# A change to a kernel

A Trainium2 kernel in raw Bass. Each change is traced through the code before it is run; then its result is given, and at the end why.

## The inputs

From the reference program:

~~~python
D_MODEL = 1024
BATCH = 1
SEQ = 256
DEPTH = 2
DEC_BATCH = 8
DEC_SEQ = 4
PAST_LEN = 1024
PAGE_SIZE = 128
N_AB = (DEPTH + 1) // 2
N_C = DEPTH // 2
MLA_HEADS = 8
Q_LORA = 384
KV_LORA = 256
NOPE_DIM = 64
ROPE_DIM = 32
QK_DIM = NOPE_DIM + ROPE_DIM
V_DIM = 64
ROPE_THETA = 10000.0
Q_BLOCK = 128
GLA_HEADS = 4
GLA_DK = 128
GLA_DV = 128
GLA_GATE_RANK = 16
GLA_TAU = 16.0
GLA_CHUNK = 64
S5_GROUP = 16
S5_GROUPS = D_MODEL // S5_GROUP
S5_STATE = 64
DT_MIN = 0.001
DT_MAX = 0.1
D_FF = 4 * D_MODEL
PLE_DIM = 256
EPS = 1e-6
IN_SPLITS = (Q_LORA, KV_LORA, ROPE_DIM, GLA_HEADS * GLA_DK, GLA_HEADS * GLA_DK,
             GLA_HEADS * GLA_DV, GLA_GATE_RANK, GLA_HEADS * GLA_DV)
IN_AB = sum(IN_SPLITS)
MIX_AB = MLA_HEADS * V_DIM + GLA_HEADS * GLA_DV
kernel_name = 'mla_gla_s5_hybrid_step'
~~~

The reference program's inputs, by name, type and shape:

~~~text
x_prompt: float32 [1, 256, 1024]
x_sample: float32 [8, 4, 1024]
cache_ckv: float32 [1, 80, 128, 256]
cache_kpe: float32 [1, 80, 128, 32]
state_gla: float32 [1, 8, 4, 128, 128]
state_s5_re: float32 [1, 8, 64, 64]
state_s5_im: float32 [1, 8, 64, 64]
page_table: int32 [8, 8]
p_prompt: float32 [2, 1, 256, 256]
p_sample: float32 [2, 8, 4, 256]
g_norm_ab: float32 [1, 1024]
w_in_ab: float32 [1, 1024, 2736]
g_qlat: float32 [1, 384]
w_uq: float32 [1, 384, 768]
g_kvlat: float32 [1, 256]
w_ukv: float32 [1, 256, 1024]
g_qh: float32 [1, 96]
g_kh: float32 [1, 96]
w_gla_a2: float32 [1, 16, 512]
b_gla_a: float32 [1, 512]
g_gla_o: float32 [1, 128]
w_out_ab: float32 [1, 1024, 1024]
g_norm_c: float32 [1, 1024]
s5_a_re: float32 [1, 64, 64]
s5_a_im: float32 [1, 64, 64]
s5_log_dt: float32 [1, 64]
s5_b_re: float32 [1, 64, 64, 16]
s5_b_im: float32 [1, 64, 64, 16]
s5_c_re: float32 [1, 64, 16, 64]
s5_c_im: float32 [1, 64, 16, 64]
s5_d: float32 [1, 1024]
w_glu: float32 [1, 1024, 2048]
g_norm_mlp: float32 [2, 1024]
w_up: float32 [2, 1024, 4096]
w_down: float32 [2, 4096, 1024]
g_norm_ple: float32 [2, 1024]
w_ple_gate: float32 [2, 1024, 1024]
w_ple_proj: float32 [2, 256, 1024]
~~~

## The kernel

This version passes the check below. Parts that the changes do not touch are left out, as marked.

~~~python
from contextlib import ExitStack
import numpy as np
# ... lines 3 to 8 stand in the diff
AX = mybir.AxisListType
P = 128
D, DB = 1024, 8
TP, NS, TS = 256, 8, 4
TN = NS * TS
T = TP + TN
H, NOPE, ROPE, VD = 8, 64, 32, 64
QK = NOPE + ROPE
QB, KB = 3, 2
# ... lines 18 to 23 left out
FB = 32
SB = 32
# ... lines 26 to 29 left out
RING = 5
UNIT = 2048
NEG = -1e30
UNITS = (["cq01", "cq2kv0", "kv1x"] + ["gq0", "gq1", "gk0", "gk1", "gv0", "gv1", "gr0", "gr1"]
         + [f"out{i}" for i in range(4)]
         + [f"up0_{i}" for i in range(16)] + [f"down0_{i}" for i in range(16)] + ["proj0"] + [f"gate0_{i}" for i in range(4)]
# ... lines 36 to 41 stand in the diff
        out[name] = (at, n)
        at += n
    return out, at
CONST, NCONST = lay([("ident", 128), ("tri", 128), ("tri4", 32), ("causal", 384), ("newmask", 32),
                     ("perm", 128), ("cosN", T), ("sinN", T), ("cosC", 256), ("sinC", 256), ("page4", 4),
                     ("seqmask", 8)])
PARAM, NPARAM = lay([("g_ab", 8), ("g_mlp0", 8), ("g_ple0", 8), ("g_c", 8), ("g_mlp1", 8), ("g_ple1", 8),
                     ("g_qlat", 3), ("g_kvlat", 2), ("g_qh", 1), ("g_kh", 1), ("g_kpe", 1), ("g_o", 1),
                     ("s5_d", 32), ("a_re", 32), ("a_im", 32), ("log_dt", 32)])
AB, NAB = lay([("wuq", QB * H * QK), ("wuk", KB * 512), ("wuv", KB * 512), ("cqn", QB * T), ("ckvn", KB * T),
# ... lines 52 to 54 left out
S5A, NS5 = lay([("Bre", SB * 128), ("Bim", SB * 128), ("Cre", SB * 5 * 32), ("Cim", SB * 5 * 32), ("toep", SB * 128),
                ("a2", FB * T), ("coef", 20 * 32)])
NARENA = max(NAB, NS5)
class Groups:
    def __init__(self):
        self.of = {}
        self.order = {"main": 0, "side": 0}
        self.freed = [0] * 8
    def add(self, name, kind, readers=1):
        n = self.order[kind]
        bank = n % 4 + (4 if kind == "side" else 0)
        self.of[name] = (kind, bank, n + 1, self.freed[bank], readers)
        self.order[kind] += 1
        self.freed[bank] += readers
def plan():
# ... lines 70 to 155 left out
    for L in range(2):
# ... lines 157 to 170 left out
        if L == 0:
# ... lines 172 to 175 left out
        for i in range(8):
            main(("down", L, i))
        side(("ss", 2 + 3 * L))
        for i in range(8):
            main(("proj", L, i))
            main(("gate", L, i), 1)
    return g
def program(nc, ins, outs):
    g = plan()
    ctx = ExitStack()
# ... lines 186 to 204 stand in the diff
            v = buf[:, offset:offset + size]
            if shape:
                keys = list(shape)
                v = v.rearrange("p (" + " ".join(keys) + ") -> p " + " ".join(keys), **{k: shape[k] for k in keys})
            return v
        ab = lambda name, **s: view(arena, *AB[name], **s)
        s5 = lambda name, **s: view(arena, *S5A[name], **s)
        cst = lambda name, **s: view(const, *CONST[name], **s)
        prm = lambda name, **s: view(par, *PARAM[name], **s)
        bc = lambda ap, shape: ap.broadcast_to(shape)
        h3 = view(hT, 0, DB * T, b=DB, t=T)
        n3 = view(nT, 0, DB * T, b=DB, t=T)
        sq3 = view(sq, 0, 4 * T, b=4, t=T)
        o1024, o96, o128, o1 = (ones[:, i * P:(i + 1) * P] for i in range(4))
        p3 = view(pT, 0, 2 * T, b=2, t=T)
        tA = tmp[:, 0:T]
        tB = tmp[:, T:2 * T]
# ... lines 222 to 255 left out
        at = kto
# ... lines 257 to 285 left out
        mix = n3
        Bre, Bim = s5("Bre", s=SB, i=4, c=32), s5("Bim", s=SB, i=4, c=32)
        Cre, Cim = s5("Cre", s=SB, i=5, c=32), s5("Cim", s=SB, i=5, c=32)
        toep = s5("toep", s=SB, i=4, c=32)
        a2 = s5("a2", f=FB, t=T)
        to0, a20, b0 = S5A["toep"][0], S5A["a2"][0], S5A["Bre"][0]
        braw = [view(arena, to0 + 512 * i, 512, s=SB, c=16) for i in range(2)]
# ... lines 293 to 298 stand in the diff
        rt = [view(arena, to + SB * JP * 2 + 1024 * i, 1024) for i in range(2)]
        vs0 = to + 3 * SB * JP
        vs = view(arena, vs0, 512, r=2, s=SB, b=NS)
        fin0 = vs0 + 512
        fin = view(arena, fin0, 64, r=2, s=SB)
        X = view(arena, b0, 2 * SB * 128, r=2, s=SB, j=128)
        x0v = view(pT, 0, 512, r=2, s=SB, b=NS)
        zq = [view(nT, 512 * i, 512, r=2, s=4, j=JP) for i in range(2)]
        zs = [view(nT, 1024 + 512 * i, 512, r=2, s=4, j=JP) for i in range(2)]
# ... lines 308 to 312 left out
        def sems(names):
            return [sem(n) for n in names.split()]
        (const_in, params_in, x_in, w_in, lin_in, p_in0, p_in1, kpe_in, table_in, wukT_in, s5raw_in, x0_in, stack_in,
         unstack_in, out_done) = sems("const_in params_in x_in w_in lin_in p_in0 p_in1 kpe_in table_in wukT_in s5raw_in x0_in "
                                      "stack_in unstack_in out_done")
        main_ready, side_ready, sumsq_step, atto_half, cpage_used = sems("main_ready side_ready sumsq_step atto_half cpage_used")
        dve_step, act_step = sems("dve_step act_step")
        (ones_set, ga_one, qbd_zero, s5_zero, toep_zero, sq_ready, n_ready, cqn_ready, ckvn_ready, kpeg_ready, kpe_squared, kper_ready, qh_ready, kh_ready,
# ... lines 321 to 332 stand in the diff
        page_in = [sem(f"page_in{i}") for i in range(4)]
        table2_in = sem("table2_in")
        cpage_in = [sem(f"cpage_in{i}") for i in range(SLOTS)]
        evacuated = [sem(f"evacuated{i}") for i in range(8)]
        block = ctx.enter_context(nc.Block())
        def result(eng, name):
            kind, bank, n = g.of[name][:3]
            eng.wait_ge(main_ready if kind == "main" else side_ready, n)
            return PS[bank]
        def bank_of(name):
            return evacuated[g.of[name][1]]
        def copied(eng, name, n=None):
            _, bank, _, before, readers = g.of[name]
            eng.wait_ge(evacuated[bank], before + (readers if n is None else n))
        def unit_done(u):
            n = UNITS[u]
            last = {"cq01": "cq1", "cq2kv0": "ckv0", "kv1x": "ga"}.get(n)
            if last is None:
                if n[:2] in ("gq", "gk", "gr"):
                    last = (n[:2], 2 * int(n[2]) + 1)
                elif n[:2] == "gv":
                    last = ("gv", int(n[2]), 2)
                elif n[:3] == "out":
                    last = ("out", 2 * int(n[3:]) + 1)
                elif n[:2] == "up":
                    last = ("up", int(n[2]), 2 * int(n[4:]) + 1)
                elif n[:4] == "down":
                    last = ("down", int(n[4]), int(n[6:]) // 2)
                elif n[:4] == "proj":
                    last = ("proj", int(n[4]), 7)
                elif n[:4] == "gate":
                    last = ("gate", int(n[4]), 2 * int(n[6:]) + 1)
                else:
                    last = ("glu_g", int(n[3:]))
            return g.of[last][2]
        def stack(eng, tokens):
            for i in tokens:
                for q in range(4):
                    eng.dma_start(ustk[32 * i:32 * i + 32].rearrange("p (b q) j -> p b q j", q=4)[:, :, q],
                                  n3[32 * q:32 * q + 32, :, i * J:(i + 1) * J]).then_inc(stack_in, 16)
        def unstack(eng, tokens):
            for i in tokens:
                for q in range(4):
                    eng.dma_start(n3[32 * q:32 * q + 32, :, i * J:(i + 1) * J],
                                  ustk[32 * i:32 * i + 32].rearrange("p (b q) j -> p b q j", q=4)[:, :, q]).then_inc(unstack_in, 16)
        @block.sync
        def _(sp):
# ... lines 380 to 383 left out
            def weights(lo, hi):
                for u in range(lo, hi):
                    if u >= RING:
                        sp.wait_ge(main_ready, unit_done(u - RING))
                    sp.dma_start(ring[u % RING][:, :], ins["stream"][u]).then_inc(unit_in[u % RING], 16)
            def page(n):
                return sp.value_load(table2[0:1, n:n + 1], min_val=0, max_val=POOL - 1)
            def page_pairs(lo, hi):
                for p in range(lo, hi):
                    if p >= 4:
                        sp.wait_ge(side_ready, g.of[("sc", p - 4)][2])
# ... lines 395 to 397 left out
            def value_pages(lo, hi):
                for n in range(lo, hi):
# ... lines 400 to 402 left out
                    if m >= 31:
                        sp.wait_ge(main_ready, g.of["ol0"][2])
                    sp.dma_start(cpages[:, n % SLOTS], ins["ckv"][bass.ds(page(n), 1)].rearrange("o p n -> (o p) n")).then_inc(cpage_in[n % SLOTS], 16)
            first = U["up0_0"] + 1
            weights(0, first)
            sp.wait_ge(table2_in, 16)
            sp.wait_ge(main_ready, g.of["kpss"][2])
# ... lines 410 to 418 left out
            sp.wait_ge(n_ready, 32)
# ... lines 420 to 425 left out
        def _(pool):
# ... lines 427 to 448 left out
            pool.wait_ge(main_ready, g.of[("att", H - 1)][2])
# ... lines 450 to 476 left out
            for i in range(8):
                pool.wait_ge(main_ready, g.of[("down", 0, i)][2])
            step = [0]
            def link(ins):
                step[0] += 1
                ins.then_inc(pool_step, 1)
                pool.wait_ge(pool_step, step[0])
# ... lines 484 to 498 left out
            n, at = 1, 1
            while n < JP:
# ... lines 501 to 509 left out
                at = 1 - at
            link(pool.tensor_copy(mag, bc(cf(4).unsqueeze(2), [P, SB, JP])))
            pool.memset(mag[:, :, 0:1], 0.0).then_inc(rotation_ready, 1)
            pool.wait_ge(main_ready, g.of[("proj", 0, 7)][2])
            pool.dma_start(pT[:, 0:512], ins["x0"]).then_inc(x0_in, 16)
            for i in range(8):
# ... lines 516 to 526 left out
                pool.tensor_copy(fin[:, :, blk], X[:, :, blk, JP]).then_inc(turned_back, 1)
            pool.wait_ge(states_ready, 1)
            pool.wait_ge(x_ready, 8)
            pool.dma_start(outs["s5_p"], arena[:, fin0:fin0 + 64]).then_inc(out_done, 16)
            pool.dma_start(outs["s5_s"], arena[:, vs0:vs0 + 512]).then_inc(out_done, 16)
            pool.dma_start(pT[:, :], ins["p"][1]).then_inc(p_in1, 16)
# ... lines 533 to 536 left out
        def _(pe):
            def bank(name):
                _, b, _, before, _ = g.of[name]
                if before:
                    pe.wait_ge(evacuated[b], before)
                return PS[b]
            def ready(ins, name):
                ins.then_inc(main_ready if g.of[name][0] == "main" else side_ready, 1)
            def unit(name):
                u = U[name]
                pe.wait_ge(unit_in[u % RING], 16 * (u // RING + 1))
                return ring[u % RING]
            def sumsq(k):
                ps = bank(("ss", k))
                for b in range(DB):
                    pe.wait_ge(sq_ready, 8 * k + b + 1)
                    mm = pe.matmul(ps[:, 0:T], o1024, sq3[:, b % 4], start=b == 0, stop=b == DB - 1)
                    if b == DB - 1:
# ... lines 555 to 560 stand in the diff
                for k in range(blocks):
                    if wait:
                        wait(k)
                    mm = pe.matmul(ps[base:base + m, 0:T], wv[:, k, col:col + m], rhs(k), start=first and k == 0, stop=last and k == blocks - 1)
                if last:
                    ready(mm, name)
            nk = lambda k: n3[:, k]
            def norm_wait(k):
                return lambda b: pe.wait_ge(n_ready, 8 * k + b + 1)
            pe.wait_ge(ones_set, 4)
            sumsq(0)
            w = unit("cq01")
            project("cq0", w, 0, P, 256, nk, norm_wait(0))
            project("cq1", w, P, P, 256, nk)
            w = unit("cq2kv0")
# ... lines 576 to 669 left out
            def values(h):
# ... lines 671 to 686 left out
            for q in range(4):
                for k in range(KB):
                    at = (q * KB + k) * 64
# ... lines 690 to 792 left out
            def weighted_values(c):
# ... lines 794 to 802 left out
                for n in range(32 * c, 32 * c + 32):
                    pe.wait_ge(cpage_in[n % SLOTS], 16 * (n // SLOTS + 1))
                    b, kk = n // NPG, n % NPG
                    for k in range(KB):
                        at = P * k + 32 * (b - 4 * c)
                        last = n == 32 * c + 31 and k == KB - 1
# ... lines 809 to 831 left out
            ready(mm, "oa")
            copied(pe, "oa")
            copied(pe, ("atto", 3))
            pe.wait_ge(gmix_ready, GH)
            for u in range(4):
                w = unit(f"out{u}")
                for c in range(2):
# ... lines 839 to 844 stand in the diff
                        project(("up", L, 2 * u + c), w, P * c, P, 256, nk, norm_wait(1 + 3 * L) if u == 0 and c == 0 else None)
                if L == 0:
                    s5_matrices()
                for i in range(8):
                    for half in range(2):
                        w = unit(f"down{L}_{2 * i + half}")
                        if i == 0:
                            for f in range(16 * half, 16 * half + 16):
                                copied(pe, ("up", L, f))
                        project(("down", L, i), w, 0, P, P, lambda k: a2[:, 16 * half + k], blocks=16, first=half == 0, last=half == 1)
            def s5_matrices():
                pe.wait_ge(b_copied, 16)
                pe.wait_ge(c_copied, 20)
                for i in range(8):
                    ps = bank(("G", i))
                    for s in range(4):
                        for n, (bm, cm) in enumerate(((Bre, Cre), (Bim, Cim))):
# ... lines 862 to 864 left out
                    ready(mm, ("G", i))
                for i in range(16):
                    ps = bank(("BT", i))
                    bm = (Bre, Bim)[i % 2]
                    for s in range(4):
                        mm = pe.transpose(ps[:, P * s:P * s + P], bm[:, 4 * (i // 2) + s].rearrange("p i c -> p (i c)"), ident)
# ... lines 871 to 877 stand in the diff
                    if i % 2 == 0:
                        w = unit(f"gate{L}_{i // 2}")
                    project(("gate", L, i), w, P * (i % 2), P, 256, nk, norm_wait(2 + 3 * L) if i == 0 else None)
            mlp(0)
# ... lines 882 to 888 left out
            pe.wait_ge(toep_d, 1)
# ... lines 890 to 897 left out
            def outputs(i):
# ... lines 899 to 902 left out
                pe.wait_ge(x_ready, i + 1)
# ... lines 904 to 908 left out
                ready(mm, ("y5", i))
            for i in range(-3, 8):
                if i + 3 < 8:
                    inputs(2 * i + 6)
# ... lines 913 to 923 stand in the diff
        def _(act):
            step = [0]
            def link(ins):
                step[0] += 1
                ins.then_inc(act_step, 1)
# ... lines 929 to 934 stand in the diff
                        copied(act, ("out", b) if k == 1 else ("down", k // 3, b))
                    else:
                        act.wait_ge(h_gated, 8 * (k - 3) + b + 1)
                    if b >= 4:
                        act.wait_ge(sumsq_step, 7 * k + b - 3)
                    act.activation(sq3[:, b % 4], h3[:, b], ACT.Square).then_inc(sq_ready, 1)
            def rsqrt(out, name, rows=P, scale=1.0):
                ps = result(act, name)
                link(act.activation(out, ps[0:rows, 0:T], ACT.Ln, scale=scale, bias=eps[0:rows, :]))
                act.activation(out, out, ACT.Exp, scale=-0.5).then_inc(bank_of(name), 1)
# ... lines 945 to 948 left out
            squares(0)
# ... lines 950 to 954 left out
            act.activation(kpen[64:96, :], ps[64:96, 0:T], ACT.Copy).then_inc(bank_of("kpe"), 1)
            ps = result(act, "ga")
            act.wait_ge(ga_one, 1)
            act.activation(ga[0:16, :], ps[0:16, 0:T], ACT.Copy).then_inc(bank_of("ga"), 1)
# ... lines 959 to 962 left out
            for i in range(GH):
                ps = result(act, ("gq", i))
                act.activation(gq[:, i], ps[:, 0:T], ACT.Copy, scale=float(GD) ** -0.5).then_inc(bank_of(("gq", i)), 1)
            act.wait_ge(kpe_in, 16 * NS * NPG)
            act.activation(kpesq.rearrange("p g k -> p (g k)"), ab("kpe"), ACT.Square).then_inc(ckpe_squared, 1)
            for i in range(GH):
                ps = result(act, ("gr", i))
                act.activation(gr[:, i], ps[:, 0:T], ACT.Exp, scale=-1.0).then_inc(bank_of(("gr", i)), 1)
# ... lines 971 to 981 left out
            for tt in range(2):
                ps = result(act, ("v", tt))
                act.activation(vtok[:, tt], ps[:, :], ACT.Copy).then_inc(bank_of(("v", tt)), 1)
            ps = result(act, "ctok")
            act.activation(ab("ctok")[0:TN, :], ps[0:TN, 0:256], ACT.Copy).then_inc(bank_of("ctok"), 1)
# ... lines 987 to 997 left out
            for h in range(H):
# ... lines 999 to 1005 left out
                if h >= 2:
                    if h % 2 == 0:
                        act.wait_ge(atto_half, h // 2)
                    else:
                        act.wait_ge(main_ready, g.of[("atto", (h - 2) // 2)][2])
                act.activation(pTt[:, h % 2], ps[:, 0:384], ACT.Copy).then_inc(bank_of(("attT", h)), 1)
            for tt in range(3):
# ... lines 1013 to 1017 left out
                act.activation(lgs[0:m, tt], lgs[0:m, tt], ACT.Ln, bias=1.0).then_inc(softplus_ready, 1)
# ... lines 1019 to 1022 left out
            act.activation(ebl, bT, ACT.Exp, scale=1 / 16).then_inc(decay_ready, 1)
            act.activation(kt, dT, ACT.Exp, scale=-1 / 16).then_inc(decay_ready, 1)
            act.activation(kd, kd, ACT.Exp, scale=1 / 16).then_inc(decay_ready, 1)
            act.wait_ge(decay_ready, 1)
            act.activation(qt, dT, ACT.Exp, scale=1 / 16).then_inc(decay_ready, 1)
            squared_keys(10, 13)
            for h in range(GH):
                ps = result(act, ("ktok", h))
                act.activation(ktok[:, h, 0:TP], ps[:, 0:TP], ACT.Copy).then_inc(bank_of(("ktok", h)), 1)
                act.activation(ktok[0:TN, h, TP:384], ps[0:TN, TP:384], ACT.Copy).then_inc(bank_of(("ktok", h)), 1)
# ... lines 1033 to 1041 left out
            def key_factors(c):
                r = ssq.rearrange("p (k b) h -> p k b h", b=NS)[:, :, 4 * c:4 * c + 4]
                act.wait_ge(ssq_ready, c + 1)
                link(act.activation(r, r, ACT.Ln, scale=1.0 / QK, bias=eps[:, :]))
                act.activation(r, r, ACT.Exp, scale=-0.5).then_inc(kfactor_ready, 1)
            def weights(c):
                copied(act, f"mB{c}")
                act.activation(S[:, :, 4 * c:4 * c + 4], S[:, :, 4 * c:4 * c + 4], ACT.Exp, scale=SCALE).then_inc(p_all, 1)
                new = ab("snew")[0:TN, P * c:P * c + P]
                act.activation(new, new, ACT.Exp, scale=SCALE).then_inc(p_all, 1)
            squared_keys(18, 19)
            key_factors(0)
            squared_keys(19, 22)
            weights(0)
            squared_keys(22, NP)
            key_factors(1)
            weights(1)
# ... lines 1059 to 1071 stand in the diff
            copied(act, "oa")
            act.wait_ge(out_done, 16 * (2 + GH))
            act.activation(cf(0), prm("log_dt"), ACT.Exp).then_inc(s5_exp, 1)
            relu(0, 0)
            relu(0, 1)
            act.wait_ge(s5_angle, 1)
            act.activation(cf(4), cf(1), ACT.Exp).then_inc(s5_sin, 1)
            act.activation(cf(5), cf(2), ACT.Sin).then_inc(s5_sin, 1)
            act.activation(cf(6), cf(2), ACT.Sin, scale=0.5).then_inc(s5_sin, 1)
            table_with_exp_and_ln()
            act.wait_ge(s5_zero, 1)
            for e in range(4):
# ... lines 1084 to 1087 left out
                for r, dst in enumerate((Bre, Bim)):
                    for half in range(2):
                        lo = 64 * half
                        act.activation(dst[lo:lo + 64, :, 3 - e, 16 * half:16 * half + 16], src[r][lo:lo + 64], ACT.Copy).then_inc(b_copied, 1)
            for e in range(5):
# ... lines 1093 to 1096 left out
                for r, dst in enumerate((Cre, Cim)):
                    for half in range(2):
                        lo = 64 * half
                        act.activation(dst[lo:lo + 64, :, e, 16 * half:16 * half + 16], src[r][lo:lo + 64], ACT.Copy,
                                       scale=1.0 if r == 0 else -1.0).then_inc(c_copied, 1)
# ... lines 1102 to 1104 left out
            for i in range(8):
                ps = result(act, ("G", i))
                copied(act, ("G", i), 2)
                for k in (2, 3):
                    act.activation(toep[32 * k:32 * k + 32, 4 * i:4 * i + 4, k:4], ps[0:32, :].rearrange("p (s i c) -> p s i c", s=4, i=4)[:, :, 0:4 - k],
                                   ACT.Copy).then_inc(bank_of(("G", i)), 1)
            for i in range(0, 16, 2):
                ps = result(act, ("BT", i))
                act.activation(Bre[:, 2 * i:2 * i + 4].rearrange("p s i c -> p (s i c)"), ps[:, :], ACT.Copy).then_inc(bank_of(("BT", i)), 1)
# ... lines 1114 to 1118 left out
            act.wait_ge(n_ready, 32)
            stack(act, range(2, 4))
            act.wait_ge(x0_in, 16)
            def sample_inputs(i):
                ps = result(act, ("v5", i))
                act.activation(vs[:, :, 2 * i:2 * i + 2], ps[:, 0:4 * J].rearrange("p (s r j) -> p r s j", s=2, r=2)[:, :, :, JP:J],
                               ACT.Copy).then_inc(bank_of(("v5", i)), 1)
            for i in range(-3, 8):
# ... lines 1127 to 1129 left out
                if i >= 0:
                    act.wait_ge(turned_back, i + 1)
                    act.activation(X[:, :, 4 * i:4 * i + 4, JP:J], x0v[:, :, 4 * i:4 * i + 4], ACT.Copy).then_inc(x_ready, 1)
                    ps = result(act, ("y5", i))
                    act.activation(ustk[:, 4 * i:4 * i + 4], ps[:, 0:4 * J].rearrange("p (s j) -> p s j", s=4), ACT.Gelu_apprx_tanh).then_inc(bank_of(("y5", i)), 1)
            for i in range(8):
# ... lines 1136 to 1149 stand in the diff
            V = nc.vector
            def link(ins):
                step[0] += 1
                ins.then_inc(dve_step, 1)
                dve.wait_ge(dve_step, step[0])
            def norm(k, gain):
                copied(dve, ("ss", k))
                for b in range(DB):
                    if k == 3:
                        o, x, r = n3[:, b].rearrange("p (i j) -> p j i", i=TS), h3[:, b].rearrange("p (j i) -> p j i", i=TS), rs[:, :].rearrange("p (j i) -> p j i", i=TS)
                    else:
                        o, x, r = n3[:, b], h3[:, b], rs[:, :]
                    V.scalar_tensor_tensor(o, x, gain[:, b:b + 1], r, ALU.mult, ALU.mult).then_inc(n_ready, 1)
# ... lines 1163 to 1165 left out
            for i in range(3):
                ps = result(dve, f"cq{i}")
                copied(dve, f"cq{i}", 1)
                V.tensor_scalar(cqn[:, i], ps[:, 0:T], prm("g_qlat")[:, i:i + 1], None, ALU.mult).then_inc(bank_of(f"cq{i}"), 1)
            for i in range(2):
                ps = result(dve, f"ckv{i}")
                copied(dve, f"ckv{i}", 1)
                V.tensor_scalar(ckvn[:, i], ps[:, 0:T], prm("g_kvlat")[:, i:i + 1], None, ALU.mult).then_inc(bank_of(f"ckv{i}"), 1)
            for name, n, x, done in (("cqss", QB, cqn, cqn_ready), ("ckvss", KB, ckvn, ckvn_ready)):
                copied(dve, name)
                V.tensor_tensor(x, x, bc((tA if n == QB else tB).unsqueeze(1), [P, n, T]), ALU.mult).then_inc(done, 1)
# ... lines 1177 to 1187 left out
            V.tensor_scalar(ab("kpe"), ab("kpe"), prm("g_kpe"), None, ALU.mult).then_inc(ckpe_scaled, 1)
            dve.wait_ge(ckpe_scaled, 1)
            kpc = ab("kpe", c=4, b=2, n=256)
            for c in range(4):
# ... lines 1192 to 1197 left out
                V.tensor_tensor(kpc[:, c], kpc[:, c], krt[:, c % 2], ALU.add).then_inc(ckpe_ready, 1)
# ... lines 1199 to 1204 left out
            for h in range(H):
                ps = result(dve, ("q", h))
                copied(dve, ("q", h), 1)
                V.tensor_scalar(qh[0:QK, h], ps[0:QK, 0:T], prm("g_qh")[0:QK], None, ALU.mult).then_inc(bank_of(("q", h)), 1)
            copied(dve, "kpe")
            V.tensor_scalar(kh[64:96, 0], kpen[64:96, :], prm("g_kh")[64:96], None, ALU.mult).then_inc(kpeg_ready, 1)
            for h in range(H):
                ps = result(dve, ("k", h))
                copied(dve, ("k", h), 1)
                V.tensor_scalar(kh[0:NOPE, h], ps[0:NOPE, 0:T], prm("g_kh")[0:NOPE], None, ALU.mult).then_inc(bank_of(("k", h)), 1)
            cosN, sinN = cst("cosN")[64:96], cst("sinN")[64:96]
            dve.wait_ge(const_in, 16)
            for h in range(H):
                ps = result(dve, ("qrot", h))
                V.tensor_tensor(tA[64:96], ps[64:96, 0:T], sinN, ALU.mult).then_inc(bank_of(("qrot", h)), 1)
# ... lines 1220 to 1226 left out
            V.tensor_tensor(tA[64:96], ps[64:96, 0:T], sinN, ALU.mult).then_inc(bank_of("krot"), 1)
# ... lines 1228 to 1234 left out
            V.tensor_tensor(kh[64:96], r96[64:96], bc(tB[64:96].unsqueeze(1), [32, H, T]), ALU.mult).then_inc(kh_ready, 1)
# ... lines 1236 to 1248 left out
            for h in range(H):
                V.tensor_tensor(snew[0:TN, :, h], ps[0:TN, TN * h:TN * h + TN].rearrange("p (b t) -> p b t", t=TS), nm, ALU.add).then_inc(bank_of("snew"), 1)
            def key_sums(lo, hi):
                for p in range(lo, hi):
                    b, k = p // 4, 2 * (p % 4)
                    for j in range(2):
                        copied(dve, ("ke", p, j))
                        V.tensor_reduce(ssq[:, (k + j) * NS + b], ksq[:, j], AX.X, ALU.add).then_inc(ksum_ready, 1)
# ... lines 1257 to 1311 left out
            for h in range(GH):
                for c in range(NCH):
                    name = ("gs", h, c % 2)
                    ps = result(dve, name)
                    add = ps[:, P * (c // 2):P * (c // 2) + P]
                    if c == 0:
                        V.tensor_copy(st[:, h, 0], add).then_inc(bank_of(name), 1)
                    else:
                        copied(dve, ("gs", h, 1 - c % 2), (c + 1) // 2)
                        V.scalar_tensor_tensor(st[:, h, c], st[:, h, c - 1], ebl[:, h, GC * c + GC - 1:GC * c + GC], add,
                                               ALU.mult, ALU.add).then_inc(bank_of(name), 1)
            for h in range(GH):
                if h >= 1:
                    dve.wait_ge(side_ready, g.of[("su", h - 1, 1)][2])
# ... lines 1326 to 1329 left out
                V.tensor_scalar(ogt[:, h], ps[:, 0:T], prm("g_o"), None, ALU.mult).then_inc(bank_of(("go", h)), 1)
# ... lines 1331 to 1336 left out
                for c in range(2):
                    ps = result(dve, ("su", h, c))
                    V.tensor_tensor(s0[h % 2][:, 4 * c:4 * c + 4], s0[h % 2][:, 4 * c:4 * c + 4], ps[:, :].rearrange("p (b v) -> p b v", v=GD),
                                    ALU.add).then_inc(bank_of(("su", h, c)), 1)
            def four(x, c):
                return x[:, :, 4 * c:4 * c + 4]
            def key_squares(c):
                last = ("sc", 16 * c + 15)
                copied(dve, last)
                dve.wait_ge(ksum_ready, 32 * c + 32)
                ss = ssq.rearrange("p (k b) h -> p k b h", b=NS)
                kp = kpss.rearrange("p (k b) -> p k b", b=NS)
                V.tensor_tensor(four(ss, c), four(ss, c), bc(four(kp, c).unsqueeze(3), [P, NPG, 4, H]), ALU.add).then_inc(ssq_ready, 1)
# ... lines 1350 to 1364 left out
            def less_maxima(c):
                ps = result(dve, f"mB{c}")
                Sc = four(S, c).rearrange("p k b c -> p k (b c)")
                V.tensor_tensor(Sc, Sc, bc(ps[:, 0:P].unsqueeze(1), [P, NPG, P]), ALU.subtract).then_inc(bank_of(f"mB{c}"), 1)
                new = ab("snew")[0:TN, P * c:P * c + P]
                V.tensor_tensor(new, new, ps[0:TN, 0:P], ALU.subtract).then_inc(bank_of(f"mB{c}"), 1)
            def over_sums(c):
                ps = result(dve, f"l{c}")
                r = rl[:, 4 * c:4 * c + 4]
                V.reciprocal(r, ps[:, 0:P].rearrange("p (b h t) -> p b h t", b=4, h=H)).then_inc(bank_of(f"l{c}"), 1)
# ... lines 1375 to 1390 left out
            key_squares(1)
            scaled_scores(1)
            maxima(1)
            less_maxima(1)
# ... lines 1395 to 1402 stand in the diff
                for i in which:
# ... lines 1404 to 1416 stand in the diff
                    if permuted:
                        h, x = h.rearrange("p (j i) -> p i j", i=TS), e.rearrange("p (i j) -> p i j", i=TS)
                    V.tensor_tensor(h, h, x, ALU.add).then_inc(h_gated, 1)
            add_to_h([("out", i) for i in range(8)])
            norm(1, prm("g_mlp0"))
            def s5_prepare():
# ... lines 1423 to 1426 left out
                are, aim = prm("a_re"), prm("a_im")
                t0, t1 = tA[:, 0:32], tA[:, 32:64]
                tt = lambda o, a, b, op: link(V.tensor_tensor(o, a, b, op))
# ... lines 1430 to 1465 left out
                def cmul(out, x, cr, ci, done):
# ... lines 1467 to 1472 left out
                    V.tensor_tensor(out[1], t16[0], t16[1], ALU.add).then_inc(done, 1)
# ... lines 1474 to 1504 left out
            w.then_inc(toep_d, 1)
# ... lines 1506 to 1512 left out
            dve.wait_ge(rotation_ready, 1)
            dve.wait_ge(stack_in, 256)
            for i in range(8):
# ... lines 1516 to 1528 left out
                V.tensor_tensor(z[:, 0], z[:, 0], zt[:, 0], ALU.add)
                link(V.tensor_tensor(z[:, 1], z[:, 1], zt[:, 1], ALU.subtract))
                if i >= 2:
                    dve.wait_ge(turned_back, i - 1)
                flat = lambda x: x.rearrange("p s j -> p (s j)")
                for r in range(2):
                    w = V.tensor_tensor_scan(flat(zs[i % 2][:, r]), flat(mag[:, 4 * i:4 * i + 4]), flat(z[:, r]), 0.0, ALU.mult, ALU.add)
                    if r == 0:
                        link(w)
                w.then_inc(scan_ready, 1)
            M = coef[:, 16 * 32:20 * 32].rearrange("p (o r s) -> p o r s", o=2, r=2)
            dve.wait_ge(turned_back, 8)
            for i in range(12, 16):
                copied(dve, ("v5", i), 1)
            for o in range(2):
# ... lines 1544 to 1556 stand in the diff
        at, n = CONST[name]
        c[rows, at:at + n] = a
    p = np.arange(P)
    put("ident", slice(None), np.eye(P))
    put("tri", slice(None), (p[:, None] <= p[None, :]) & (p[:, None] // GC == p[None, :] // GC))
# ... lines 1562 to 1567 left out
    half = ROPE // 2
    perm = np.zeros((P, P))
    for j in range(0, P, ROPE):
        for m in range(half):
# ... lines 1572 to 1587 left out
def arrays(a):
    a = {k: np.asarray(v) for k, v in a.items()}
    f = np.float32
    def blocks(w):
# ... lines 1592 to 1598 left out
    at = np.cumsum([0, 384, 256, 32, 512, 512, 512, 16, 512])
# ... lines 1600 to 1614 left out
    glu = a["w_glu"][0]
# ... lines 1616 to 1660 left out
def kernel(**inputs):
# ... lines 1662 to 1665 left out
    ins = {k: nc.dram_tensor(f"in_{k}", v.shape, mybir.dt.from_np(v.dtype), kind="ExternalInput").ap() for k, v in data.items()}
# ... lines 1667 to 1680 left out
~~~

## The check

Each version is built for the chip and then run in the instruction-level simulator with its race detector on. The run must end, and the outputs must be finite and agree with the reference within bounds. A version can fail by a data race, a semaphore race, a deadlock, NaN or inf, wrong values, a read of memory that it has not written, or a refusal by the build. The simulator fills memory that was never written with NaN and refuses most reads of bytes that still belong to an earlier tile. The race detector takes semaphore waits and drains, with what follows from them, as order. Queue order serves between TensorE's matmuls and transposes, except in the row-tile case below; on another engine it does not order a compute instruction's write after an earlier compute instruction's read, whatever the distance. It also counts as data races, when nothing orders them, two engines on one PSUM bank and 32-partition quadrant, reads included; two matmuls from different row tiles of one tiling mode into one bank and quadrant; and two Pool instructions in which different Q7 cores both read or both write the same 16 partitions, the cores being counted from each operand's start partition. A wait on an engine's compute instruction covers its earlier compute instructions. Most reads of SBUF or PSUM bytes last written under another tensor's name are refused, padding included.

## Change 1, to the kernel above

~~~diff
--- before.py
+++ after.py
@@ -3,6 +3,7 @@
 import concourse.bass as bass
 from concourse import mybir
 F32 = mybir.dt.float32
+F32R = mybir.dt.float32r
 I32 = mybir.dt.int32
 ALU = mybir.AluOpType
 ACT = mybir.ActivationFunctionType
@@ -36,6 +37,8 @@
          + [f"glu{i}" for i in range(8)]
          + [f"up1_{i}" for i in range(16)] + [f"down1_{i}" for i in range(16)] + ["proj1"] + [f"gate1_{i}" for i in range(4)])
 U = {n: i for i, n in enumerate(UNITS)}
+SPLIT = U["glu0"]
+HI = 5
 def lay(sizes):
     at, out = 0, {}
     for name, n in sizes:
@@ -186,19 +189,26 @@
     with ctx:
         sb = lambda name, n, dt=F32: ctx.enter_context(nc.sbuf_tensor(name, [P, n], dt))
         sem = lambda name: ctx.enter_context(nc.semaphore(name))
-        ring = [sb(f"ring{i}", UNIT) for i in range(RING)]
+        shared = [(f"ring{i}", UNIT) for i in range(RING)] + [("nT", DB * T), ("pT", 2 * T), ("arena", NARENA)]
+        with ExitStack() as names:
+            inside, used = ([("a2hi", FB * T)] + [(f"hi{i}", UNIT) for i in range(HI)] + [("nhi", DB * T), ("phi", 2 * T)]), S5A["Bre"][0]
+            assert used == 0
+            used = sum(size for _, size in inside)
+            inside += [("between", S5A["a2"][0] - used), ("a2lo", FB * T)]
+            assert inside[-2][1] > 0
+            split = {n: names.enter_context(nc.sbuf_tensor(f"{n}_split", [P, size], F32R)) for n, size in shared[:-1] + inside}
+        whole = {n: sb(n, size) for n, size in shared}
+        ring = [whole[f"ring{i}"] for i in range(RING)]
+        nT, pT, arena = whole["nT"], whole["pT"], whole["arena"]
         hT = sb("hT", DB * T)
-        nT = sb("nT", DB * T)
         sq = sb("sq", 4 * T)
         rs = sb("rs", T)
         const = sb("const", NCONST)
         par = sb("par", NPARAM)
         ones = sb("ones", 4 * P)
-        pT = sb("pT", 2 * T)
         eps = sb("eps", 1)
         table = sb("table", NS * NPG, I32)
         table2 = sb("table2", NS * NPG, I32)
-        arena = sb("arena", NARENA)
         tmp = sb("tmp", 600)
         PS = [ctx.enter_context(nc.psum_tensor(f"ps{i}", [P, 512], F32)) for i in range(8)]
         def view(buf, offset, size, **shape):
@@ -293,6 +303,15 @@
         craw = [view(arena, to0 + 1024 + 512 * i, 512, s=SB, c=16) for i in range(2)]
         cur = [view(arena, to0 + 2048 + 512 * i, 512, s=SB, c=16) for i in range(2)]
         t16 = [view(arena, to0 + 3072 + 512 * i, 512, s=SB, c=16) for i in range(2)]
+        a2hi = view(split["a2hi"], 0, FB * T, f=FB, t=T)
+        a2lo = view(split["a2lo"], 0, FB * T, f=FB, t=T)
+        nlo = view(split["nT"], 0, DB * T, b=DB, t=T)
+        plo = view(split["pT"], 0, 2 * T, b=2, t=T)
+        lo_parts = [split[f"ring{i}"] for i in range(RING)]
+        hi_parts = [split[f"hi{i}"][:, :] for i in range(HI)]
+        nhi = view(split["nhi"], 0, DB * T, b=DB, t=T)
+        phi = view(split["phi"], 0, 2 * T, b=2, t=T)
+        as_whole = lambda ap: ap.bitcast(F32)
         ustk = view(arena, a20, SB * J, s=SB, j=J)
         to = a20 + SB * J
         rcos, rsin, mag = (view(arena, to + SB * JP * i, SB * JP, s=SB, j=JP) for i in range(3))
@@ -321,12 +340,12 @@
          qbd_ready, qpe_ready, negmax_ready, p_exp, p_ready, softplus_ready, lg_ready, diff_ready, decay_ready, gla_ready,
          vmask_ready, gmix_ready, ckpe_squared, ckpe_scaled, ckpe_ready, m_ready, diag_ready, p_all, states_ready, ksum_ready, ssq_ready, kfactor_ready,
          gate_exp, h_gated, s5_exp, s5_sin, s5_lambda, s5_angle, b_power, c_power, b_copied, c_copied, pow_done, x_start, scan_ready,
-         pool_step, rotation_ready, turned_back, toep_d, x_ready) = sems(
+         hi_ready, unit_split, n_hi, n_split, a_hi, a_split, p_hi, p_split, gate_ready, pool_step, rotation_ready, turned_back, toep_d, x_ready) = sems(
             "ones_set ga_one qbd_zero s5_zero toep_zero sq_ready n_ready cqn_ready ckvn_ready kpeg_ready kpe_squared kper_ready qh_ready kh_ready "
             "qbd_ready qpe_ready negmax_ready p_exp p_ready softplus_ready lg_ready diff_ready decay_ready gla_ready "
             "vmask_ready gmix_ready ckpe_squared ckpe_scaled ckpe_ready m_ready diag_ready p_all states_ready ksum_ready ssq_ready kfactor_ready "
             "gate_exp h_gated s5_exp s5_sin s5_lambda s5_angle b_power c_power b_copied c_copied pow_done x_start scan_ready "
-            "pool_step rotation_ready turned_back toep_d x_ready")
+            "hi_ready unit_split n_hi n_split a_hi a_split p_hi p_split gate_ready pool_step rotation_ready turned_back toep_d x_ready")
         unit_in = [sem(f"unit_in{i}") for i in range(RING)]
         s0_in = [sem(f"s0_in{i}") for i in range(2)]
         s0_out = [sem(f"s0_out{i}") for i in range(2)]
@@ -555,6 +574,25 @@
                         ready(mm, ("ss", k))
                     else:
                         mm.then_inc(sumsq_step, 1)
+            def split_unit(name):
+                u = U[name]
+                pe.wait_ge(unit_split, u - SPLIT + 1)
+                return hi_parts[(u - SPLIT) % HI], lo_parts[u % RING]
+            def project_split(name, w, col, width, rhs, wait=None, blocks=DB, last=True, first=True):
+                ps = bank(name) if first else PS[g.of[name][1]]
+                wh, wl = (x[:, 0:blocks * width].rearrange("p (k n) -> p k n", n=width) for x in w)
+                for k in range(blocks):
+                    if wait:
+                        wait(k)
+                    xh, xl = rhs(k)
+                    pe.matmul(ps[:, 0:T], wh[:, k, col:col + P], xh, start=first and k == 0, stop=False)
+                    pe.matmul(ps[:, 0:T], wh[:, k, col:col + P], xl, start=False, stop=False)
+                    mm = pe.matmul(ps[:, 0:T], wl[:, k, col:col + P], xh, start=False, stop=last and k == blocks - 1)
+                if last:
+                    ready(mm, name)
+            nsplit = lambda k: (nhi[:, k], nlo[:, k])
+            def split_wait(k):
+                return lambda b: pe.wait_ge(n_split, 8 * k + b + 1)
             def project(name, w, col, m, width, rhs, wait=None, base=0, off=0, blocks=DB, last=True, first=True):
                 ps = bank(name) if first else PS[g.of[name][1]]
                 wv = w[:, off:off + blocks * width].rearrange("p (k n) -> p k n", n=width)
@@ -839,6 +877,18 @@
                     project(("out", 2 * u + c), w, P * c, P, 256, nk)
             def mlp(L):
                 sumsq(1 + 3 * L)
+                if L == 1:
+                    for u in range(16):
+                        w = split_unit(f"up{L}_{u}")
+                        for c in range(2):
+                            project_split(("up", L, 2 * u + c), w, P * c, 256, nsplit, split_wait(1) if u == 0 and c == 0 else None)
+                    for i in range(8):
+                        for half in range(2):
+                            w = split_unit(f"down{L}_{2 * i + half}")
+                            project_split(("down", L, i), w, 0, P, lambda k: (a2hi[:, 16 * half + k], a2lo[:, 16 * half + k]),
+                                          (lambda k: pe.wait_ge(a_split, 16 * half + k + 1)) if i == 0 else None,
+                                          blocks=16, first=half == 0, last=half == 1)
+                    return
                 for u in range(16):
                     w = unit(f"up{L}_{u}")
                     for c in range(2):
@@ -871,7 +921,16 @@
                     ready(mm, ("BT", i))
             def ple(L):
                 sumsq(2 + 3 * L)
-                pe.wait_ge(p_in1 if L else p_in0, 16)
+                if L == 1:
+                    wp = split_unit(f"proj{L}")
+                    pe.wait_ge(p_split, 1)
+                    for i in range(8):
+                        project_split(("proj", L, i), wp, P * i, D, lambda k: (phi[:, k], plo[:, k]), blocks=2)
+                        if i % 2 == 0:
+                            w = split_unit(f"gate{L}_{i // 2}")
+                        project_split(("gate", L, i), w, P * (i % 2), 256, nsplit, split_wait(2) if i == 0 else None)
+                    return
+                pe.wait_ge(p_in0, 16)
                 wp = unit(f"proj{L}")
                 for i in range(8):
                     project(("proj", L, i), wp, P * i, P, D, lambda k: p3[:, k], blocks=2)
@@ -913,11 +972,10 @@
                     inputs(2 * i + 7)
                 if i >= 0:
                     outputs(i)
-            pe.wait_ge(unstack_in, 256)
             for i in range(8):
-                w = unit(f"glu{i}")
-                project(("glu_a", i), w, 0, P, 256, nk)
-                project(("glu_g", i), w, P, P, 256, nk)
+                w = split_unit(f"glu{i}")
+                project_split(("glu_a", i), w, 0, 256, nsplit, split_wait(0) if i == 0 else None)
+                project_split(("glu_g", i), w, P, 256, nsplit)
             mlp(1)
             ple(1)
         @block.scalar
@@ -929,6 +987,8 @@
                 act.wait_ge(act_step, step[0])
             def squares(k):
                 for b in range(DB):
+                    square(k, b)
+            def square(k, b):
                     if k == 0:
                         act.wait_ge(x_in, 16)
                     elif k in (1, 2, 5):
@@ -1059,13 +1119,32 @@
             def relu(L, i):
                 ps = result(act, ("up", L, i))
                 act.activation(a2[:, i], ps[:, 0:T], ACT.Relu).then_inc(bank_of(("up", L, i)), 1)
-            def gates(base, names):
+            parts = [0]
+            def hi_unit(u):
+                while parts[0] <= min(u - SPLIT, len(UNITS) - 1 - SPLIT):
+                    v = parts[0]
+                    parts[0] += 1
+                    act.wait_ge(unit_in[(v + SPLIT) % RING], 16 * ((v + SPLIT) // RING + 1))
+                    if v >= HI:
+                        act.wait_ge(main_ready, unit_done(v + SPLIT - HI))
+                    act.activation(hi_parts[v % HI], ring[(v + SPLIT) % RING][:, :], ACT.Copy).then_inc(hi_ready, 1)
+            def n_hi_parts(wait):
+                for b in range(DB):
+                    wait(b)
+                    act.activation(nhi[:, b], n3[:, b], ACT.Copy).then_inc(n_hi, 1)
+            def gates(base, names, unit_of=None):
                 for i in range(8):
                     n = base + i
+                    if unit_of:
+                        hi_unit(unit_of(i) + 2)
                     ps = result(act, names[i])
                     if n >= 2:
                         act.wait_ge(h_gated, n - 1)
-                    act.activation((tA, tB)[n % 2], ps[:, 0:T], ACT.Exp, scale=-1.0).then_inc(bank_of(names[i]), 1)
+                    e = (tA, tB)[n % 2]
+                    act.activation(e, ps[:, 0:T], ACT.Exp, scale=-1.0).then_inc(bank_of(names[i]), 1)
+                    copied(act, names[i])
+                    link(act.activation(e, e, ACT.Ln, bias=1.0))
+                    act.activation(e, e, ACT.Exp, scale=-1.0).then_inc(gate_ready, 1)
             squares(1)
             rsqrt(rs[:, :], ("ss", 1))
             act.wait_ge(params_in, 16)
@@ -1136,14 +1215,30 @@
                 copied(act, ("y5", i))
             unstack(act, range(2, 4))
             table_with_exp_and_ln()
-            gates(8, [("glu_g", i) for i in range(8)])
+            hi_unit(U["glu2"])
+            act.wait_ge(unstack_in, 256)
+            n_hi_parts(lambda b: None)
+            gates(8, [("glu_g", i) for i in range(8)], lambda i: U[f"glu{i}"])
             squares(4)
             rsqrt(rs[:, :], ("ss", 4))
+            n_hi_parts(lambda b: act.wait_ge(n_ready, 32 + b + 1))
+            def a_hi_part(i):
+                copied(act, ("up", 1, i))
+                act.activation(a2hi[:, i], a2[:, i], ACT.Copy).then_inc(a_hi, 1)
             for i in range(FB):
+                hi_unit(U["up1_0"] + i // 2 + 2)
                 relu(1, i)
-            squares(5)
+                if i:
+                    a_hi_part(i - 1)
+            a_hi_part(FB - 1)
+            act.wait_ge(p_in1, 16)
+            act.activation(phi, p3, ACT.Copy).then_inc(p_hi, 1)
+            for i in range(8):
+                hi_unit(U["down1_0"] + 2 * i + 3)
+                square(5, i)
             rsqrt(rs[:, :], ("ss", 5))
-            gates(16, [("gate", 1, i) for i in range(8)])
+            n_hi_parts(lambda b: act.wait_ge(n_ready, 40 + b + 1))
+            gates(16, [("gate", 1, i) for i in range(8)], lambda i: U[f"gate1_{i // 2}"])
         @block.vector
         def _(dve):
             step = [0]
@@ -1395,8 +1490,8 @@
             over_sums(1)
             ps = result(dve, "oa")
             V.tensor_copy(mix[:, 0:4, TP:T], ps[:, 0:128].rearrange("p (k t) -> p k t", k=4)).then_inc(bank_of("oa"), 1)
-            def add_to_h(names):
-                for i, n in enumerate(names):
+            def add_to_h(names, at=0):
+                for i, n in enumerate(names, at):
                     ps = result(dve, n)
                     V.tensor_tensor(h3[:, i], h3[:, i], ps[:, 0:T], ALU.add).then_inc(bank_of(n), 1)
             def up(L, which):
@@ -1404,13 +1499,40 @@
                     ps = result(dve, ("up", L, i))
                     copied(dve, ("up", L, i), 1)
                     V.tensor_tensor(a2[:, i], a2[:, i], ps[:, 0:T], ALU.mult).then_inc(bank_of(("up", L, i)), 1)
-            def gated(base, values, gates, permuted=False):
+            parts = [0]
+            def lo_unit(u):
+                while parts[0] <= min(u - SPLIT, len(UNITS) - 1 - SPLIT):
+                    v = parts[0]
+                    parts[0] += 1
+                    dve.wait_ge(hi_ready, v + 1)
+                    x = ring[(v + SPLIT) % RING]
+                    V.tensor_tensor(lo_parts[(v + SPLIT) % RING][:, :], x[:, :], as_whole(hi_parts[v % HI]), ALU.subtract).then_inc(unit_split, 1)
+            def n_lo(k, b):
+                dve.wait_ge(n_hi, 8 * k + b + 1)
+                V.tensor_tensor(nlo[:, b], n3[:, b], as_whole(nhi[:, b]), ALU.subtract).then_inc(n_split, 1)
+            def norm_split(k, gain, use):
+                copied(dve, ("ss", k))
+                for b in range(DB + 1):
+                    if b < DB:
+                        V.scalar_tensor_tensor(n3[:, b], h3[:, b], gain[:, b:b + 1], rs[:, :], ALU.mult, ALU.mult).then_inc(n_ready, 1)
+                    if b:
+                        n_lo(use, b - 1)
+            def up_split(i):
+                if i < FB:
+                    lo_unit(U["up1_0"] + i // 2 + 2)
+                    ps = result(dve, ("up", 1, i))
+                    copied(dve, ("up", 1, i), 1)
+                    V.tensor_tensor(a2[:, i], a2[:, i], ps[:, 0:T], ALU.mult).then_inc(bank_of(("up", 1, i)), 1)
+                if i:
+                    dve.wait_ge(a_hi, i)
+                    V.tensor_tensor(a2lo[:, i - 1], a2[:, i - 1], as_whole(a2hi[:, i - 1]), ALU.subtract).then_inc(a_split, 1)
+            def gated(base, values, gates, permuted=False, unit_of=None):
                 for i in range(8):
+                    if unit_of:
+                        lo_unit(unit_of(i) + 2)
                     e = (tA, tB)[(base + i) % 2]
                     ps = result(dve, values[i])
-                    copied(dve, gates[i])
-                    link(V.tensor_scalar(e, e, 1.0, None, ALU.add))
-                    link(V.reciprocal(e, e))
+                    dve.wait_ge(gate_ready, base + i + 1)
                     V.tensor_tensor(e, e, ps[:, 0:T], ALU.mult).then_inc(bank_of(values[i]), 1)
                     copied(dve, values[i])
                     h, x = h3[:, i], e
@@ -1544,13 +1666,21 @@
                 link(V.tensor_tensor(xt[:, o], x0v, bc(M[:, o].unsqueeze(3), [P, 2, SB, NS]), ALU.mult))
             link(V.tensor_tensor(vs, vs, xt[:, :, 0], ALU.add))
             V.tensor_tensor(vs, vs, xt[:, :, 1], ALU.add).then_inc(states_ready, 1)
-            gated(8, [("glu_a", i) for i in range(8)], [("glu_g", i) for i in range(8)], permuted=True)
-            norm(4, prm("g_mlp1"))
+            lo_unit(U["glu2"])
+            for b in range(DB):
+                n_lo(0, b)
+            gated(8, [("glu_a", i) for i in range(8)], [("glu_g", i) for i in range(8)], permuted=True, unit_of=lambda i: U[f"glu{i}"])
+            norm_split(4, prm("g_mlp1"), 1)
             dve.wait_ge(out_done, 16 * (2 + GH + 2))
-            up(1, range(FB))
-            add_to_h([("down", 1, i) for i in range(8)])
-            norm(5, prm("g_ple1"))
-            gated(16, [("proj", 1, i) for i in range(8)], [("gate", 1, i) for i in range(8)])
+            for i in range(FB + 1):
+                up_split(i)
+            dve.wait_ge(p_hi, 1)
+            V.tensor_tensor(plo, p3, as_whole(phi), ALU.subtract).then_inc(p_split, 1)
+            for i in range(8):
+                lo_unit(U["down1_0"] + 2 * i + 3)
+                add_to_h([("down", 1, i)], i)
+            norm_split(5, prm("g_ple1"), 2)
+            gated(16, [("proj", 1, i) for i in range(8)], [("gate", 1, i) for i in range(8)], unit_of=lambda i: U[f"gate1_{i // 2}"])
 def constants():
     c = np.zeros((P, NCONST), np.float32)
     def put(name, rows, a):
~~~

### Trace

1. The hunks, in order.
- `F32R`; `SPLIT = U["glu0"]`, `HI = 5`.
- SBUF: `*_split` tensors in float32r are placed first and released. `ring`, `nT`, `pT` and `arena` are then placed over them, with `a2hi`, `hi0..4`, `nhi`, `phi`, `between`, `a2lo` inside the arena.
- Views on both sets of names; fifteen names in the semaphore list, nine of them new (`hi_ready`, `unit_split`, `n_hi`, `n_split`, `a_hi`, `a_split`, `p_hi`, `p_split`, `gate_ready`).
- PE: `split_unit`, `project_split` (three matmuls per block), used for glu, `mlp(1)`, `ple(1)`. The PE waits on `unstack_in` and `p_in1` go.
- ACT: `squares` becomes a loop over `square(k, b)`; `hi_unit`, `n_hi_parts`, `a_hi_part`; the gates do Ln and Exp there; the down phase interleaves `hi_unit` with `square(5, i)`.
- DVE: `lo_unit`, `n_lo`, `norm_split`, `up_split`; `add_to_h` gets an offset; `gated` waits on `gate_ready`.

2. Correction to step 1: the changed semaphore line holds nine new names; the others on it stood there before. The string has the same nine in the same order, so the unpacking fits.

3. Layout. The S5 sizes are Bre 4096, Bim 4096, Cre 5120, Cim 5120, toep 4096, so `a2` starts at 22528. The inside list is 9216 + 5·2048 + 2304 + 576 = 22336, which makes `between` 192 columns. `a2lo` then starts at 22528, exactly on `a2`. The two asserts hold. No net SBUF is added beyond the old buffers.

4. Are bytes read under the wrong name? A ring slot is written by DMA as `ring`, read by ACT and DVE as `ring`, then written as `ring_split` and read by PE as `ring_split`. `n3` is rewritten whole before each later split. `a2[:, i]` is written by `relu` and the multiply under the arena's name, and `a2lo[:, i-1]` touches other columns. `hi_parts` and `nhi` are written by ACT before `as_whole` bitcasts the same tensor. This closes.

5. Overlaid S5 data. `hi0..4` cover columns 9216 to 19456, which is Cre, Cim and the head of toep, and PE reads these in `outputs`. ACT runs `hi_unit(U["glu2"])` after `result(act, ("y5", i))` for i up to 7, and that waits for the last `outputs` matmul. TensorE matmuls complete in program order, so the reads are done. X in columns 0 to 8192 is overwritten only by `a2hi`, later still. The place of `xt` is in lines left out, so it is not judged.

6. Removed waits. PE no longer waits for `unstack_in` 256, but ACT does before `n_hi_parts`, DVE follows `n_hi`, and PE follows `n_split` 1 to 8. `p_in1` is waited for by ACT, then `p_hi`, then `p_split`. The order follows through the chain. Both close.

7. Norm counts. Norms 0 to 3 give `n_ready` 32; ACT waits for 33..40 and then 41..48. `n_split` reaches 8, 16, 24, against `split_wait` of 0, 1, 2. `nhi` is rewritten only after `ss` 4 or 5, whose matmuls follow the readers in PE order. Closed.

8. Unit numbering. Before glu0 stand 3+8+4+16+16+1+4 = 52 units, so SPLIT = 52; up1 is 60..75, down1 is 76..91, proj1 92, gate1 93..96. The part number is v = u − 52. Unit u needs unit u − 5 finished, both in SP's wait and ACT's.

9. Glu trips. At i = 0, parts 0..2 exist. At i = 3, `hi_unit(57)` needs unit 52, meaning `("glu_g", 0)`, and ACT has already read that bank. At i = 7 it is unit 61, which needs 56, or glu4. No cycle.

10. Up trips. At i = 31, `hi_unit(60 + 15 + 2)` reaches unit 77, down1_1. `relu(1, i)` comes before `a_hi_part(i-1)`, and DVE at i multiplies before it waits for `a_hi` i. PE's up i needs the bank of up i−4, which both have released. No cycle. `vs` and `fin`, under late columns of `a2`, are still guarded by DVE's `out_done` wait before it frees any up bank.

11. Gate arithmetic. ACT's Ln follows `copied(act, names[i])`, and `link` orders the last Exp after it. DVE waits for `gate_ready` at base + i + 1, which is 24 at the end. `tA` and `tB` reuse is held by `h_gated` n − 1. Closed.

12. Down phase, first trips. ACT loops `hi_unit(U["down1_0"] + 2 * i + 3)` and then `square(5, i)`. At i = 0 units go up to 79, that is down1_3. Then `square(5, 0)` waits for `copied(act, ("down", 1, 0))`. DVE does `lo_unit(79)`, then adds down 0. PE has down1_0 and down1_1. This moves. At i = 1 unit 81 needs unit 76, so `("down", 1, 0)`, which is done.

13. Middle trip, i = 4. `hi_unit(76 + 11)` reaches unit 87, down1_11, v = 35, so `hi_ready` becomes 36. Then comes `square(5, 4)`. Does its slot wait fit here? The body has `if b >= 4:` and `act.wait_ge(sumsq_step, 7 * k + b - 3)`, which is 35 + 4 − 3 = 36.

14. Who brings `sumsq_step` to 36? `sumsq(k)` increments it once for each b except the last: seven per call. Calls 0 to 4 give 35. The 36th is the b = 0 matmul of `sumsq(5)`. That call is `sumsq(2 + 3 * L)` at the head of `ple(1)`, and PE reaches it only after `mlp(1)` has issued all eight down groups.

15. Can PE finish `mlp(1)` meanwhile? Groups 0 to 5 use down1_0..11, so they can run. Group 6 calls `split_unit("down1_12")`: u = 88, and it waits for `unit_split` 88 − 52 + 1 = 37. DVE's part v = 36 waits for `hi_ready` 37. ACT issues that part in `hi_unit` at i = 5, behind `square(5, 4)`.

16. Might another path make part 36 earlier? `parts` advances only in `hi_unit`, and the calls before i = 5 stop at unit 87. The cycle is therefore ACT on `sumsq_step` 36, PE on `unit_split` 37, and DVE on `hi_ready` 37. The old order, with `squares(5)` whole, had no ACT work that PE's downs needed; the interleaving puts such work behind a wait that PE meets later.

17. Remaining places. The tail of `ple(1)` is never reached. Operands are float32r on both sides of each split matmul with float32 PSUM, and the largest moving operand is 288 columns, within a bank. The Trainium skill does not state a rule against float32r outputs of ACT or DVE; the verdict does not rest on it.

18. Weighing. The names, the overlays and the norm and gate counts close on the printed lines. The cycle of steps 13 to 16 is independent of timing and certain on every schedule. A build refusal over float32r is possible but nothing printed shows it. The forecast is that the run stops with ACT, DVE and PE waiting on each other in the second MLP's down projection.

Verdict before the run: it deadlocks (chance of passing: 3 in 100).

### Result

The version deadlocked.

~~~text
DeadlockException: Deadlock detected!
simulate(): machine quiescent with 18 timeline(s) still parked — deadlock:
  core 0 I-11500: parked on SemWait { wait: SyncWait { sync_type: semaphore, id: 171, ant_name: Some("hi_ready"), wait_mode: sem_ge_imm, wait_value: Some(37), wait_reg: None }, receive_overhead_ns: 7 }
  core 0 I-2136: parked on SemWait { wait: SyncWait { sync_type: semaphore, id: 115, ant_name: Some("main_ready"), wait_mode: sem_ge_imm, wait_value: Some(281), wait_reg: None }, receive_overhead_ns: 0 }
  core 0 I-3340: parked on SemWait { wait: SyncWait { sync_type: semaphore, id: 159, ant_name: Some("h_gated"), wait_mode: sem_ge_imm, wait_value: Some(24), wait_reg: None }, receive_overhead_ns: 8 }
[cut]
~~~

## Trying a fix

Steps 13 to 16 found it. The `hi_ready` 37 in the message is DVE's wait of step 15, for part 36, unit 88. The wait for `main_ready` 281 is likely SP's, for `("down", 1, 6)`, and `h_gated` 24 a later one. The message is cut after three waits.

~~~diff
--- before.py
+++ after.py
@@ -1236,4 +1236,7 @@
             for i in range(8):
                 hi_unit(U["down1_0"] + 2 * i + 3)
+                if i < 4:
+                    square(5, i)
+            for i in range(4, 8):
                 square(5, i)
             rsqrt(rs[:, :], ("ss", 5))
~~~

Only squares 0 to 3, which need no `sumsq_step`, stay between the parts. At i = 7 ACT reaches unit 93, which needs unit 88, so `("down", 1, 6)`; its parts come at i = 5. PE can then finish `mlp(1)` and enter `sumsq(5)`, which brings `sumsq_step` to 36. The late `copied` waits precede the next releases of those banks. The remaining risk is a hidden fault in the last stage, float32r accuracy, or the unseen place of `xt`. Chance of passing: 80 in 100.

The patched version passed the check.

The run confirms that the cycle is gone and that nothing it hid fails the check; the patched version was not run on a chip. The patch cures the fault: it adds no wait, and only gives up the interleaving of squares 4 to 7 with the down parts. The remainder of the change stays. The reading of `main_ready` 281 and `h_gated` 24 was marked as likely, and the pass does not settle it.

## Why change 1 failed

The rule comes from the code: a wait must not stand in front of work that its own signal needs. Before the change ACT's last work for PE's down groups, `relu`, stood ahead of `squares(5)`, so its wait there could stand until PE came to `sumsq(5)`. A chip would hang too (not run), since the cycle lies in the program's own semaphore values.

The trace in hindsight. The verdict was right. Steps 13 to 16 decided it; 36, 35, 87 and 37 recount correctly. The 35 counts `sumsq(2)` and `sumsq(3)`, whose calls stand in left-out lines. Step 16's "had no ACT work that PE's downs needed" holds only from `squares(5)` on, since `relu` writes `a2`, which the downs read.

Step 1 is false: "fifteen names in the semaphore list". The changed line holds fourteen, nine new and five old.

Step 4 is false: "`n3` is rewritten whole before each later split". `norm_split` writes block b and then splits block b − 1, so only the block being split need be complete.

Step 5's account of what `outputs` reads rested on left-out lines. Its span is also loose: Cre begins at column 8192, so `hi0..4`, from column 9216, cover only the rest of it. Step 8 is too broad for ACT, which waits for unit u − 5 only under `if v >= HI:`, so not for units 52 to 56. Neither bears on the verdict.

The patched version settles step 17's doubt about float32r outputs for the build and the simulator, and likewise step 5's open question on `xt`; it does not settle either for a chip. No second fault showed.

To carry over. When a change interleaves operand preparation with other work on one engine's queue, compute each wait in that work and check that the matching increment can be reached without any operand that this engine prepares after the wait.
